# A change to a kernel

A Trainium2 kernel in raw Bass. Each change is traced through the code before it is run; then its result is given, and at the end why.

## The inputs

From the reference program:

~~~python
D_MODEL = 1024
BATCH = 1
SEQ = 256
DEPTH = 2
RET_HEADS = 4
RET_DK = 128
RET_DV = 128
RET_CHUNK = 128
ROPE_BASE = 10000.0
NSA_HEADS = 8
NSA_KV_GROUPS = 2
NSA_HPG = NSA_HEADS // NSA_KV_GROUPS
NSA_HD = 64
CMP_BLOCK = 32
CMP_STRIDE = 16
SLC_BLOCK = 64
N_SELECT = 8
FORCED_LOCAL = 2
FORCE_BONUS = 1.0e4
WINDOW = 512
Q_BLOCK = 128
HGRN_HEADS = 8
HGRN_DK = D_MODEL // HGRN_HEADS
HGRN_DV = D_MODEL // HGRN_HEADS
HGRN_CHUNK = 64
D_FF = -(-8 * D_MODEL // (3 * 256)) * 256
EPS = 1e-6
EVEN_SIZES = ([RET_HEADS * RET_DK] * 2 + [RET_HEADS * RET_DV] * 2 + [NSA_HEADS * NSA_HD]
              + [NSA_KV_GROUPS * NSA_HD] * 6 + [3 * NSA_HEADS])
EVEN_IN = sum(EVEN_SIZES)
EVEN_MIX = RET_HEADS * RET_DV + NSA_HEADS * NSA_HD
ODD_SIZES = [HGRN_HEADS * HGRN_DK] * 2 + [HGRN_HEADS * HGRN_DV] * 2
ODD_IN = sum(ODD_SIZES)
ODD_MIX = HGRN_HEADS * HGRN_DV
N_EVEN = (DEPTH + 1) // 2
N_ODD = DEPTH // 2
CHUNK = 64
N_A_LAYERS = DEPTH // 2
N_B_LAYERS = DEPTH - N_A_LAYERS
def setup_inputs(seed=0):
    out = dict(first_inputs(seed))
    for name, value in second_inputs(seed + 1).items():
        if name != "x":
            out[name + "_2"] = value
    return out
def setup_inputs(seed=0):
    import zlib
    import numpy as np
    out = dict(_drawn_inputs(seed))
    spreads = {}
    factors = {'cmp_pos_k': 8.0, 'a_subln_g_2': 8.0, 'b_rel_bias_2': 5.777}
    for name, (base, spread) in spreads.items():
        noise = np.random.default_rng([zlib.crc32(name.encode()), seed]).standard_normal(out[name].shape)
        drawn = base * np.exp(spread * noise) if base else spread * noise
        out[name] = __import__('jax').numpy.asarray(drawn.astype(out[name].dtype))
    for name, factor in factors.items():
        out[name] = (out[name] * factor).astype(out[name].dtype)
    return out
~~~

## The kernel

This version passes the check below. Parts that the changes do not touch are left out, as marked.

~~~python
import itertools
from collections import namedtuple
from contextlib import ExitStack
import numpy as np
import concourse.bass as bass
from concourse import mybir
ALU = mybir.AluOpType
ACT = mybir.ActivationFunctionType
X_AX = mybir.AxisListType.X
F = mybir.dt.float32
R = mybir.dt.float32r
B16 = mybir.dt.bfloat16
# ... lines 13 to 23 left out
C_ID, C_CM, C_KM, C_CMP, C_RC, C_RS, C_AC, C_AS = 0, 128, 384, 640, 672, 928, 1184, 1312
# ... lines 25 to 112 left out
NQ, N5, N6, RQ, RK, RV, RG = 0, 512, 1024, 1304, 1816, 2328, 2840
E_AT = [(NQ, 512), (N5, 512), (N6, 280), (RQ, 512), (RK, 512), (RV, 512), (RG, 512)]
# ... lines 115 to 140 left out
    for st in range(8):
# ... lines 142 to 181 left out
STREAM, UNITS, BEGIN = stream_and_units()
# ... lines 183 to 191 left out
FIRST = [UNITS[BEGIN[st]].chunk for st in range(8)]
def frees(kind, key):
    return {"QT": ("QC",), "TT": ("TC",), "CA": ("CG",), "SC": ("NO",) if key[0] == 0 and key[1] < 2 else ("WL",), "DC": ("NF",), "R1": ("R8",), "MT": ("ML",),
            "FB": ("FJ",), "GB": ("GF",), "T1": ("TA", "TV"), "H1": ("H5", "HA"), "O1": ("O3",), "KT": ("KA", "KV")}[kind]
def read_plan():
    plan, turn, lane, before, ends = {}, {}, {}, {}, {}
    count, holder = {}, {}
    for st, text in enumerate(PLAN):
# ... lines 200 to 217 left out
-1: -XT 0 0; -SQ 0 0; -XH 0 0; HI 0; -XL 0 0; -XT 0 1; LO 0; -XT 1 0
0: HI 1; -XH 0 1; -XT 1 1; -XL 0 1; -SQ 0 1; HI 2; -XH 1 0
1: -XL 1 0; HI 3; -XH 1 1; -XL 1 1; HI 4; -SQ 1 0; -SQ 1 1; -RS 0; HI 5
2: EV 0 0
3: -RS 1; EV 0 1
# ... lines 223 to 251 left out
49: TR 0 1 1; NW 2 1 1
50: CPV 2 1 1; CPA 2 1 1; CPA 0 1 1; EV 6 0; WH 2 1 0; TR 2 1 1; GS 0; NA 2 1 0
51: AV 0 1 1; AV 2 1 0; R2A 0; AV 2 1 1; R1 0 @2; NO 0 1 1; R2V 0; WL 2 1 0
53: R3 0; NA 2 1 1; WH 2 1 1; WL 2 1 1; R4 0; GS 1; EV 6 1; R1 1 @1
54: R2A 1; R2V 1; R6 0; GT 0; R7 0; R5 0; R3 1
55: GT 1; R4 1; R8 0
57: R6 1; R5 1; MT 2 @0
58: R7 1; R8 1; MH 2; ML 2
61: MT 3 @1
62: MH 3; ML 3
65: RES 0 0; XT 0 0; SQ 0 0; RES 1 0; XH 0 0
66: XL 0 0
68: XT 1 0; XH 1 0; XL 1 0
""",
"""
1: -RES 1 1; -RES 0 1; -SQ 0 1; -XT 0 1; -XH 0 1; -SQ 1 1
# ... lines 268 to 274 stand in the diff
16: HT 0 1; GX 1; HL 0 0; GA 1
17: SG 1; HT 0 0; HL 0 1; HH 0 1; UX 1; HU 1
18: HB 1; HW 1; GX 2; GA 2
19: SG 2; UX 2; HU 2
20: HB 2; HW 2; GX 3; GA 3
21: SG 3; UX 3; HU 3
22: HB 3; HW 3; GX 4; GA 4
23: SG 4; UX 4; HU 4
24: HB 4; HW 4; GX 5; GA 5
25: SG 5; UX 5; HU 5
26: HB 5; HW 5; GX 6; GA 6
27: SG 6; UX 6; HU 6
28: HB 6; HW 6; GX 7; GA 7
29: SG 7; UX 7; HU 7
30: HB 7; HW 7; GX 8; GA 8
31: SG 8; UX 8; HU 8
# ... lines 291 to 313 left out
70: RES 0 0; SQ 0 0; XT 0 0; XH 0 0; B3
72: XL 0 0
74: RES 0 1; SQ 0 1; XT 0 1
75: XH 0 1
77: XL 0 1
92: XT 1 0; RES 1 0; SQ 1 0
93: XH 1 0
94: XL 1 0; RS 0
95: SQ 1 1
""",
"""
1: -RES 1 1; -XT 1 1; -XH 1 1; -RS 1
# ... lines 326 to 334 left out
19: FA 1; H1 0 0 @0; T1 0 @2; TV 0; EV 2 0
20: H2 0 0
21: FD 1; TA 0; FE 1
22: EV 2 1
23: HA 0 0; FG 1; H2 0 1; H2 1 0; EV 3 0
25: H3 0 0; FF 1; H4 0 0
26: H1 0 1 @2; H1 1 0 @0
27: H5 0 0
28: FJ 1; H3 0 1; H1 1 1 @1
29: H3 1 0; H2 1 1
30: H4 0 1; H4 1 0; HA 0 1; H3 1 1; H5 0 1; HA 1 0; GB 0 @2; GC 0; EV 3 1; H4 1 1
31: H5 1 0
32: GF 0; FB 2 @2
33: HA 1 1; FA 2; H5 1 1
35: DB 0; FD 2
36: FE 2
38: H1 2 0 @1; H2 2 0; FF 2; T1 1 @0; TV 1; EV 4 0; FG 2; TA 1; EV 4 1
40: GC 1; HA 2 0; EV 5 0; H2 2 1; FJ 2; H2 3 0
43: H3 2 0; H4 2 0; GB 1 @2
44: H1 2 1 @0; H5 2 0; GF 1; H1 3 1 @1; H1 3 0 @2
45: H3 2 1; H3 3 0; H4 2 1; H2 3 1; HA 2 1
46: H5 2 1; O1 0 @0; H4 3 0; H4 3 1; H3 3 1; H5 3 1; H5 3 0
47: O2 0; HA 3 0; O3 0; HA 3 1; H1 4 0 @1; T1 2 @2; TV 2; MT 0 @0; H2 4 0; MH 0; TA 2; EV 5 1
49: ML 0; H3 4 0
50: H1 4 1 @0; FB 3 @2; H2 4 1; H4 4 0
51: H5 4 0; H3 4 1; HA 4 0; DB 1; FA 3; H1 5 0 @1
52: H2 5 0; H4 4 1; FD 3; EV 6 0; H3 5 0; FE 3
53: HA 4 1
54: H4 5 0; H5 4 1; H1 5 1 @0; HA 5 0; FF 3; H2 5 1; H5 5 0; FG 3
55: O1 1 @1; H3 5 1; O2 1; EV 6 1; H4 5 1; HA 5 1; TA 3; MH 1
56: T1 3 @2; FJ 3
57: H5 5 1; H1 6 0 @0; O3 1; MT 1 @1
# ... lines 367 to 374 stand in the diff
66: GF 3
67: O1 3 @1; MT 2 @0; O3 3; ML 2
69: ML 3; MH 3
71: MT 3 @1
75: RES 0 0; SQ 0 0; XT 0 0; RES 1 0
76: XH 0 0; XT 1 0; XL 0 0
79: RES 0 1; XH 1 0; XL 1 0; SQ 0 1
""",
"""
# ... lines 384 to 390 stand in the diff
17: SG 1; HT 0 1; HL 0 0; UX 1; HH 0 1; HL 0 1; HU 1
18: HB 1; HW 1; GX 2; GA 2
19: SG 2; UX 2; HU 2
20: HB 2; HW 2; GX 3; GA 3
21: SG 3; UX 3; HU 3
22: HB 3; HW 3; GX 4; GA 4
23: SG 4; UX 4; HU 4
24: HB 4; HW 4; GX 5; GA 5
25: SG 5; UX 5; HU 5
26: HB 5; HW 5; GX 6; GA 6
27: SG 6; UX 6; HU 6
28: HB 6; HW 6; GX 7; GA 7
29: SG 7; UX 7; HU 7
30: HB 7; HW 7; GX 8; GA 8
31: SG 8; UX 8; HU 8
32: HB 8; HW 8; GX 9; GA 9
33: SG 9; UX 9; HU 9
# ... lines 408 to 426 left out
72: SQ 0 0
74: RES 0 0; SQ 0 1
82: RES 0 1
91: RES 1 0; SQ 1 0
92: RS 0
94: AP 0 0; AP 1 0; XT 0 0; XH 0 0
95: XL 0 0; XT 1 0; XH 1 0; SQ 1 1; RES 1 1; RS 1
""",
"""
2: -XL 1 0; -AP 0 1; -XT 0 1; -XH 0 1; -AP 1 1
3: -XT 1 1; -XH 1 1; -XL 0 1
# ... lines 438 to 474 left out
56: ML 3; RES 0 0; MH 3
59: BN 0 0
60: RES 1 0; BN 1 0
61: AG 0; RS 0
62: AP 0 0; AP 1 0; XT 0 0; XH 0 0
63: XL 0 0; RES 1 1
""",
"""
0: -XT 1 0; -RES 0 1; -BN 1 1
1: -XH 1 0; -BN 0 1; -AG 1; -RS 1; -XL 1 0
2: -AP 0 1; -XT 0 1; -AP 1 1
3: -XT 1 1; -XH 0 1; -XL 0 1
4: -XL 1 1; -XH 1 1; SI 0 0
7: SI 0 1
11: HM 0 0
13: HH 0 0
16: GX 1; HM 0 1; HT 0 1; HL 0 0; GA 1
17: HT 0 0; SG 1; HH 0 1; HL 0 1; UX 1; HU 1
# ... lines 493 to 528 left out
70: RES 0 0; BN 0 0
74: RES 0 1
82: BN 0 1
85: TBM 1
92: RES 1 0; BN 1 0
93: AG 0; RS 0
94: AP 0 0; XT 0 0; XH 0 0
95: AP 1 0; XT 1 0; XL 0 0; RES 1 1
""",
"""
1: -BN 1 1; -XH 1 0
2: -AG 1; -RS 1; -XL 1 0; -AP 0 1; -AP 1 1; -XT 0 1
3: -XH 0 1; EV 0 0; -XL 0 1; -XT 1 1
4: -XH 1 1; -XL 1 1
# ... lines 543 to 567 left out
33: WL 2 1; MK 3 1; AV 2 0; AV 3 0; AV 2 1; SC 3 1 @0; NW 3 1; WL 3 0; RES 0 0
35: EX 3 1
42: TR 3 1; CPV 3 1; BN 0 0; RES 1 0; BN 1 0
43: CPA 3 1; AG 0; WH 3 1; WL 3 1; AV 3 1; AP 0 0
44: RS 0
45: AP 1 0; XT 0 0; XH 0 0
46: XL 0 0
47: RES 0 1; BN 0 1; XT 1 0
""",
"""
2: -RES 1 1; -BN 1 1; -XH 1 0; -AG 1; -XL 1 0; -RS 1; -AP 0 1; -AP 1 1; -XT 0 1
3: -XL 0 1; -XH 0 1; -XT 1 1
4: -XH 1 1; SI 0 0; -XL 1 1
7: SI 0 1
12: HM 0 0; HH 0 0
14: HL 0 0
16: GX 1; HT 0 0; HM 0 1; GA 1
17: HT 0 1; HH 0 1; HL 0 1; SG 1; UX 1; HU 1
# ... lines 586 to 619 left out
52: HB 18; HW 18; TBL
70: RES 0 0; BN 0 0
74: RES 0 1; BN 0 1
92: RES 1 0; BN 1 0; AG 0
93: RS 0
94: AP 0 0
95: AP 1 0; RES 1 1; BN 1 1; AG 1; RS 1; AP 0 1; AP 1 1
""",
]
class Tally:
    def __init__(self):
        self.n = 0
    def up(self):
        self.n += 1
        return 1
# ... lines 635 to 641 stand in the diff
    "CA": "compressed", "CB": "gelu_argument", "CE": "gelu_exp", "CD": "gelu_done", "CF": "compress_out",
    "CG": "compress_copied", "GD": "gates_clamped", "GE": "gates_ready", "SC": "scores", "MK": "scores_masked",
    "EX": "scores_exp", "RC": "sums_inverted", "TR": "weights_turned", "CPA": "weights_copied_act",
    "CPV": "weights_copied_dve", "AV": "attention_out", "NO": "attention_normed", "RO": "rotated",
    "R1": "ret_turned", "R2A": "ret_copied_act", "R2V": "ret_copied_dve", "R3": "ret_scores", "R4": "ret_decayed",
    "R5": "ret_out", "R6": "ret_stats", "R7": "ret_rstd", "R8": "ret_gated", "GS": "ret_gate_clamped",
    "GT": "ret_gate_sigmoid", "NW": "weights_normed", "NA": "branches_added", "WH": "turned_hi", "WL": "turned_lo", "MT": "mixed_turned", "MH": "mixed_hi", "ML": "mixed_lo",
    "B1": "bound_begun", "B2": "bound_exp", "B3": "bound_ready", "FB": "forget_clamped", "FA": "forget_softplus",
    "FD": "forget_bounded", "FE": "forget_logs", "FF": "forget_log", "FG": "forget_hi", "FJ": "forget_done",
    "GB": "gate_clamped", "GC": "gate_sigmoid", "GF": "gate_done", "T1": "heads_turned", "TA": "heads_copied_act",
    "TV": "heads_copied_dve", "H1": "decay_sums", "H2": "decays", "H3": "decayed", "H4": "level_scores",
    "H5": "scores_summed", "DB": "diagonal_placed", "HA": "scores_copied", "O1": "hgrn_out", "O2": "hgrn_rstd",
    "O3": "hgrn_gated", "KT": "qk_turned", "KA": "q_copied_a", "KV": "k_copied_a", "QX": "head_half_copied", "QA": "head_half_added", "DC": "diff_scores",
    "CB2": "diff_combined", "NQ": "diff_rstd", "NF": "diff_normed", "P1": "lam_products", "P2": "lam_exp",
    "P3": "lam_ready", "TBM": "bias_masked", "MB": "positions_placed",
}
def program(nc, a, out):
    ctx = ExitStack()
    with ctx:
# ... lines 661 to 676 left out
        CN = sb("CN", [128, NCONST], F, above)
        CP = sb("CP", [128, NCOLP], F, above)
        LC = sb("LC", [128, 2176], F, above)
        GB = LC[:, 0:2048].rearrange("p (g c) -> p g c", g=2)
# ... lines 681 to 690 left out
        QT = sb("QT", [128, 4, 256], F, e0)
# ... lines 692 to 705 left out
        HM = sb("HM", [128, 192], F, e1)
# ... lines 707 to 723 left out
        ones = sb("ones", [128, 128], F, ffn)
        spread = sb("spread", [128, 256], F, ffn)
# ... lines 726 to 728 left out
        S = {kind: sem(f"s_{name}") for kind, name in SIGNALS.items()}
        s_unit, s_hi, s_lo = sem("s_unit_done"), sem("s_w_hi"), sem("s_w_lo")
        s_dve, s_act, s_const, s_ones = sem("s_dve_own"), sem("s_act_own"), sem("s_eps_set"), sem("s_ones_set")
        d_raw = [sem(f"d_raw{i}") for i in range(NR)]
        d_id, d_cp, d_cn, d_ret, d_cw, d_hg, d_hn, d_par = [sem(f"d_{n}") for n in (
            "ident", "cols", "consts", "ret", "cmp_w", "hg", "hgrn_rows", "diff_rows")]
# ... lines 735 to 744 left out
        ident = CN[:, C_ID:C_ID + 128]
# ... lines 746 to 750 left out
        rstd = {(st, t): small(1) for st in range(-1, 8) for t in range(2)}
# ... lines 752 to 761 left out
        def nth(kind, *key):
            return TURN[kind, key]
# ... lines 764 to 812 left out
        def _(e):
# ... lines 814 to 823 left out
            def gb_rows(i):
                e.dma_start(GB[:, 0, :], a["lng"][D * i:D * i + D].partition_broadcast(128)).then_inc(d_ln[i], 16)
                e.dma_start(GB[:, 1, :], a["lnb"][D * i:D * i + D].partition_broadcast(128)).then_inc(d_ln[i], 16)
            first = {st: UNITS[BEGIN[st]].chunk for st in range(8)}
            def feed(c):
# ... lines 829 to 849 left out
                if c == first[1] + 14:
                    e.wait_ge(s_unit, BEGIN[1])
                    e.dma_start(HN[:, 0:D], a["lbl"].partition_broadcast(128)).then_inc(d_hn, 16)
                    e.dma_start(HN[:, D:D + 128], a["hng"].partition_broadcast(128)).then_inc(d_hn, 16)
                    e.dma_start(HM[:, :], a["hg"][:, 1152:1344]).then_inc(d_hn, 16)
                if c == first[3] + 12:
                    e.wait_ge(S["H5"], 16)
                    e.dma_start(GB[:, 0, :], a["fng"].partition_broadcast(128)).then_inc(d_fn, 16)
                if c == first[4] + 6:
                    e.wait_ge(s_unit, BEGIN[4])
                    e.dma_start(AG[:, 0:128], a["asg"].partition_broadcast(128)).then_inc(d_par, 16)
                    e.dma_start(AG[:, 128:384], a["alam"].partition_broadcast(128)).then_inc(d_par, 16)
                if c == first[4] + 12:
                    e.wait_ge(S["AP"], 4)
                    gb_rows(0)
                if c == first[5] + 16:
                    e.wait_ge(S["AP"], 8)
                    gb_rows(1)
                if c == first[6] + 12:
                    e.wait_ge(S["AP"], 12)
                    gb_rows(2)
                if c == first[7] + 16:
                    e.wait_ge(S["AP"], 16)
                    gb_rows(3)
            def bias_rows(p):
                if p < 2:
                    e.wait_ge(s_unit, BEGIN[5])
# ... lines 877 to 881 left out
            for st in range(8):
                for u in range(-1, BEGIN[st + 1] - BEGIN[st]):
# ... lines 884 to 886 left out
                    for c in SPLIT_AT.get(BEGIN[st] + u + 1, ()) if u >= 0 else ():
                        if c + 2 < len(STREAM):
                            feed(c + 2)
            for i, (b, t) in enumerate(((0, 0), (1, 0), (0, 1), (1, 1))):
                e.wait_ge(S["AP"], nth("AP", 7, b, t))
# ... lines 892 to 895 left out
        def _(e):
# ... lines 897 to 902 left out
            def product(i):
# ... lines 904 to 951 left out
                for j, kt in enumerate(u.kts):
# ... lines 953 to 955 left out
                    if final:
                        m.then_inc(s_unit, 1)
            def turned_product(u):
# ... lines 959 to 966 left out
                elif blk > 1:
                    e.wait_ge(S["HM" if part else "SI"], nth("HM" if part else "SI", st, 0, blk - 2))
                elif part == 0 and st < 4:
                    e.wait_ge(S["RV"], nth("RV", st))
# ... lines 971 to 976 left out
                m.then_inc(s_unit, 1)
# ... lines 978 to 980 left out
            def turned_heads(u):
                _, n = u.blk
                h, o = u.chunk % NH, head_bank(n)
                before = B_ORDER.index(("qk", n // 4)) - 1
                e.wait_ge(s_hi, u.chunk + 1)
                if n % 4 > 1:
                    half_added(n - 2)
                elif B_ORDER[before][0] == "qk":
                    half_added(4 * B_ORDER[before][1] + 2 + n % 4)
                else:
                    evicted(6, before, n % 4)
                for kt in u.kts:
                    e.matmul(o[:, :], whi[h][:, 128 * kt:128 * kt + 128], xx[:, kt, :], start=kt == 0, stop=False)
                e.wait_ge(s_lo, u.chunk + 1)
                for kt in u.kts:
                    m = e.matmul(o[:, 0:256], wlo[h][:, 128 * kt:128 * kt + 128], xx[:, kt, 0:256], start=False,
# ... lines 997 to 1002 stand in the diff
                for _ in range(n):
                    e.matmul(G[1][:, 0:128], PJ0[:, 0, 0:128], PJ0[:, 0, 0:128], start=True, stop=True)
            def x_turn(key):
                st, b, t = key
                if st < 0:
                    e.wait_ge(d_x[b, t], 16)
                    e.wait_ge(d_id, 16)
                elif norm_kind(st) == "gain":
                    e.wait_ge(S["RES"], nth("RES", *key))
                else:
                    e.wait_ge(S["AP"], nth("AP", *key))
                for k, of in LANE_END.get((st, t), ()) if st >= 0 and st % 2 == 0 else ():
                    e.wait_ge(S[k], nth(k, *of))
                for i in range(4):
                    m = e.transpose(A[t][:, 512 * b + 128 * i:512 * b + 128 * i + 128],
                                    X[:, t, 512 * b + 128 * i:512 * b + 128 * i + 128], ident)
# ... lines 1019 to 1021 left out
            def hidden_turn(key):
                st, b, t = key
                e.wait_ge(S["HM"], nth("HM", *key))
                for i in range(4):
                    m = e.transpose(A[t][:, 128 * i:128 * i + 128], sa[:, t, 128 * i:128 * i + 128], ident)
                m.then_inc(S["HT"], 1)
            def mixed_turn(key):
# ... lines 1029 to 1033 left out
                for t in range(2):
                    for i in range(2):
                        m = e.transpose(tile[:, 256 * i + 128 * t:256 * i + 128 * t + 128],
                                        MX[:, t, 256 * p + 128 * i:256 * p + 128 * i + 128], ident)
                m.then_inc(S["MT"], 1)
            def q_turn(key):
# ... lines 1040 to 1043 left out
                for i in range(4):
                    m = e.transpose(tile[:, 128 * i:128 * i + 128], PJ0[:, t, NQ + 128 * i:NQ + 128 * i + 128], ident)
                m.then_inc(S["QT"], 1)
            def keys_turn(key):
# ... lines 1048 to 1052 left out
                for t in range(2):
                    m = e.transpose(tile[:, 128 * t:128 * t + 128], PJ0[:, t, at:at + 128], ident)
# ... lines 1055 to 1107 left out
            def weights_turn(key):
# ... lines 1109 to 1116 left out
                for i in range(2 if key[0] == 4 else 4):
                    for b in range(nb):
                        m = e.transpose(tile[0:kp, (i * nb + b) * 128:(i * nb + b) * 128 + 128],
                                        s[:, 2 * i if key[0] == 4 else i, 128 * b:128 * b + kp], ident)
# ... lines 1121 to 1154 left out
            def ret_turn(key):
# ... lines 1156 to 1161 left out
                for i in range(2):
                    for q in range(2):
                        for t in range(2):
                            at = (RK if q else RQ) + 128 * (2 * hp + i)
                            o = 512 * i + 256 * q + 128 * t
                            m = e.transpose(tile[:, o:o + 128], PJ0[:, t, at:at + 128], ident)
# ... lines 1168 to 1178 left out
            def ret_out(key):
# ... lines 1180 to 1183 left out
                for i in range(2):
                    b, v = 512 * i, RV + 128 * (2 * hp + i)
# ... lines 1186 to 1191 left out
            def heads_turn(key):
# ... lines 1193 to 1196 left out
                for i in range(2):
                    for k in range(2):
                        for t in range(2):
                            at, o = 1024 * (u % 3) + (0 if k else 256) + 128 * i, 512 * i + 256 * k + 128 * t
                            m = e.transpose(tile[:, o:o + 128], PJ1[:, t, at:at + 128], ident)
                m.then_inc(S["T1"], 1)
            def decay_sums(key):
                _, h, t = key
                tile, _ = lane_of("H1", key)
                lh = slice(256 * (h // 2 % 2) + 128 * (h % 2), 256 * (h // 2 % 2) + 128 * (h % 2) + 128)
                lane_free("H1", key)
# ... lines 1208 to 1218 left out
                m.then_inc(S["H1"], 1)
            def level_scores(key):
                _, h, t = key
                tile, w = lane_of("H1", key)
                M, kq = w[0], QK[h % 2]
                e.wait_ge(S["H3"], nth("H3", *key))
# ... lines 1225 to 1242 left out
                m.then_inc(S["H4"], 1)
            def hgrn_out(key):
                _, u = key
                tile, _ = lane_of("O1", key)
                lane_free("O1", key)
# ... lines 1248 to 1259 left out
                m.then_inc(S["O1"], 1)
            def qk_turn(key):
# ... lines 1262 to 1266 left out
                for t in range(2):
                    for q in range(2):
                        for i in range(2):
                            o, at = (q * 2 + i) * 256 + 128 * t, 512 * p + 256 * q + 128 * i
                            m = e.transpose(tile[:, o:o + 128], PJ2[:, t, at:at + 128], ident)
                m.then_inc(S["KT"], 1)
            steps = {"XT": x_turn, "HT": hidden_turn, "RM": rstd_rows, "MT": mixed_turn, "QT": q_turn, "TT": keys_turn,
                     "CA": compress_in, "CF": compress_out, "TR": weights_turn, "AV": weighted, "R1": ret_turn,
                     "R3": ret_scores, "R5": ret_out, "T1": heads_turn, "H1": decay_sums, "H4": level_scores,
                     "O1": hgrn_out, "KT": qk_turn, "DC": pair_scores,
# ... lines 1277 to 1279 left out
            for st in range(8):
                for u in range(-1, BEGIN[st + 1] - BEGIN[st]):
                    if u >= 0:
                        product(BEGIN[st] + u)
                    for kind, key in PLACE.get((st, u), ()):
                        if kind in steps:
                            steps[kind](key)
        @block.vector
        def _(e):
# ... lines 1289 to 1294 left out
            def residual(key):
                st, b, t = key
                x, ps = X[:, t, 512 * b:512 * b + 512], G[b][:, 512 * t:512 * t + 512]
                e.wait_ge(s_unit, ENDS[st, ("o", b), t])
                if st in (1, 3):
                    e.wait_ge(S["RS"], nth("RS", st - 1, t))
                    e.scalar_tensor_tensor(out=x, in0=ps, scalar=rstd[st - 1, t], in1=x, op0=ALU.mult,
                                           op1=ALU.add).then_inc(S["RES"], 1)
                    return
                e.scalar_tensor_tensor(out=x if st < 4 else ps, in0=x, scalar=1.0 if st < 4 else ALPHA, in1=ps,
                                       op0=ALU.mult, op1=ALU.add).then_inc(S["RES"], 1)
            def x_lo(key):
                st, b, t = key
                sl = (slice(None), slice(4 * b, 4 * b + 4), slice(128 * t, 128 * t + 128))
                e.wait_ge(S["XH"], nth("XH", *key))
# ... lines 1310 to 1318 left out
            def layer_stats(key):
                st, b, t = key
                e.wait_ge(S["RES"], nth("RES", *key))
# ... lines 1322 to 1326 left out
            def apply_norm(key):
# ... lines 1328 to 1330 left out
                if norm_kind(st) == "final":
                    e.wait_ge(d_fn, 16)
                    e.wait_ge(S["RS"], nth("RS", st, t))
                    e.scalar_tensor_tensor(out=x, in0=x, scalar=rstd[st, t], in1=GB[:, 0, c], op0=ALU.mult,
                                           op1=ALU.mult).then_inc(S["AP"], 1)
                    return
                e.wait_ge(d_ln[st - 4], 32)
                e.wait_ge(S["AG"], nth("AG", st, t))
                e.scalar_tensor_tensor(out=ps, in0=ps, scalar=norm_mv[st, t][:, 0:1], in1=GB[:, 0, c],
                                       op0=ALU.subtract, op1=ALU.mult).then_inc(s_dve, dv.up())
                e.wait_ge(S["RS"], nth("RS", st, t))
                own()
                e.scalar_tensor_tensor(out=x, in0=ps, scalar=rstd[st, t], in1=GB[:, 1, c], op0=ALU.mult,
                                       op1=ALU.add).then_inc(S["AP"], 1)
            def gate_times_up(key):
                st, b, t = key
                s_, ps = sa[:, t, :], G[1][:, 512 * t:512 * t + 512]
                e.wait_ge(s_unit, ENDS[st, ("u", b), t])
                e.wait_ge(S["SI"], nth("SI", *key))
                e.tensor_tensor(s_, ps, s_, ALU.mult).then_inc(S["HM"], 1)
            def hidden_lo(key):
                st, b, t = key
# ... lines 1353 to 1366 stand in the diff
                e.wait_ge(S["GX"], nth("GX", *key))
                if st > 4:
                    e.tensor_tensor(o, o, sg[:, blk % 4, :], ALU.add).then_inc(S["GA"], 1)
                    return
                e.tensor_tensor(o, o, sg[:, blk % 4, :], ALU.add).then_inc(s_dve, dv.up())
                e.wait_ge(S["RV"], nth("RV", st))
                own()
                e.tensor_tensor(o, o, rows[:, :], ALU.mult).then_inc(S["GA"], 1)
            def hidden_made(key):
                st, blk = key
                o = turned_bank(key, 1)[:, 0:256]
                e.wait_ge(S["UX"], nth("UX", *key))
                e.tensor_tensor(o, o, su[:, blk % 4, :], ALU.add).then_inc(s_dve, dv.up())
                e.wait_ge(S["SG"], nth("SG", *key))
                own()
                e.tensor_tensor(o, o, sg[:, blk % 4, :], ALU.mult).then_inc(S["HU"], 1)
# ... lines 1383 to 1551 left out
            def rotate(key):
# ... lines 1553 to 1564 left out
                if st == 0:
                    e.wait_ge(d_cn, 16)
                    e.wait_ge(S["RS"], nth("RS", -1, t))
                if nth("RO", *key) > 1:
                    e.wait_ge(S["RO"], nth("RO", *key) - 1)
                e.wait_ge(s_unit, ENDS[st, blk, t])
                scale = rstd[-1, t] if st == 0 else 1.0
                e.scalar_tensor_tensor(out=y[:, :, 0:half], in0=ps[:, :, half:w], scalar=scale, in1=s0, op0=ALU.mult,
                                       op1=ALU.mult)
                e.scalar_tensor_tensor(out=y[:, :, half:w], in0=ps[:, :, 0:half], scalar=scale, in1=s1, op0=ALU.mult,
                                       op1=ALU.mult).then_inc(s_dve, dv.up())
                own()
                e.scalar_tensor_tensor(out=ps, in0=ps, scalar=scale, in1=co, op0=ALU.mult,
# ... lines 1578 to 1628 left out
            def ret_gate_clamp(key):
# ... lines 1630 to 1632 left out
                e.tensor_scalar(w1c[:, t, 0:512], G[0][:, 512 * t:512 * t + 512], rstd[-1, t], -80.0, ALU.mult,
# ... lines 1634 to 1687 left out
            def gate_clamp(key):
                _, u = key
                tile, _ = lane_of("GB", key)
                for k, of in BEFORE["GB", key]:
                    e.wait_ge(S[k], nth(k, *of))
                e.wait_ge(S["EV"], max(nth("EV", 2, H_BLOCK[u, 1], t) for t in range(2)))
                e.tensor_scalar(heads4(tile[:, 0:512], 2), both_halves(2, 1024 * (u % 3) + 768), -1.0, 80.0,
                                ALU.mult, ALU.min).then_inc(S["GB"], 1)
            def gate_done(key):
                _, u = key
                tile, _ = lane_of("GB", key)
                at = 1024 * (u % 3) + 768
                ng = HN[:, D:D + 128].unsqueeze(1).to_broadcast([128, 2, 128])
                e.wait_ge(S["GC"], nth("GC", *key))
# ... lines 1702 to 1705 left out
            def heads_copy(key):
# ... lines 1707 to 1709 left out
                if u:
                    e.wait_ge(S["H4"], max(nth("H4", 2, 2 * u - 1, t) for t in range(2)))
# ... lines 1712 to 1715 left out
            def decay_heads(key):
                _, h, t = key
                tile, w = lane_of("H1", key)
                kq = QK[h % 2]
                e.wait_ge(S["TV" if h % 2 else "TA"], nth("TV" if h % 2 else "TA", 2, h // 2))
                if h >= 4 and t == 0:
                    e.wait_ge(S["O1"], nth("O1", 2, h // 2 - 2))
                e.wait_ge(S["H2"], nth("H2", *key))
# ... lines 1724 to 1732 left out
                e.memset(tile[:, 0:128], 0.0).then_inc(S["H3"], 1)
            def sum_levels(key):
                _, h, t = key
                tile, w = lane_of("H1", key)
                if h >= 4:
                    e.wait_ge(S["DB"], nth("DB", 2, h // 2 - 2))
                e.wait_ge(S["H4"], nth("H4", *key))
                e.tensor_tensor(w[1][:, 0:192], tile[:, 512:704], HM[:, :], ALU.mult).then_inc(s_dve, dv.up())
                own()
                e.tensor_reduce(DG[:, 2 * (h % 4) + t, :], w[1][:, 0:192].rearrange("p (l c) -> p c l", c=32),
                                X_AX, ALU.add).then_inc(S["H5"], 1)
            def diagonal_blocks(key):
# ... lines 1745 to 1747 left out
                e.wait_ge(S["H5"], max(nth("H5", 2, 2 * u + i, t) for i in range(2) for t in range(2)))
                e.wait_ge(S["HA"], max(nth("HA", 2, 2 * u + i, t) for i in range(2) for t in range(2)))
# ... lines 1750 to 1753 left out
            def hgrn_gate(key):
                _, u = key
                tile, _ = lane_of("O1", key)
# ... lines 1757 to 1792 left out
            def lam_products(key):
                e.wait_ge(d_par, 32)
                for i in range(2):
                    m = e.tensor_tensor(AG[:, 128 + 128 * i:192 + 128 * i], AG[:, 128 + 128 * i:192 + 128 * i],
                                        AG[:, 192 + 128 * i:256 + 128 * i], ALU.mult)
                m.then_inc(s_dve, dv.up())
                e.tensor_scalar(AG[:, 0:128], AG[:, 0:128], 1.0 - LAM0, None, ALU.mult)
                own()
                for i in range(2):
                    m = e.tensor_reduce(lam[:, i:i + 1], AG[:, 128 + 128 * i:192 + 128 * i], X_AX, ALU.add)
                m.then_inc(S["P1"], 1)
            def lam_ready(key):
                e.wait_ge(S["P2"], 1)
                e.tensor_tensor(lam[:, 4:5], lam[:, 2:3], lam[:, 3:4], ALU.subtract).then_inc(s_dve, dv.up())
                own()
                e.tensor_scalar(lam[:, 5:6], lam[:, 4:5], LAM0, None, ALU.add).then_inc(S["P3"], 1)
# ... lines 1809 to 1815 stand in the diff
                     "RC": invert_sums, "CB2": diff_combine, "CPV": copy_weights, "NW": norm_weights, "NO": branch_sum, "NA": branches_added, "WL": turned_lo, "RO": rotate,
                     "R2V": ret_copy, "R4": ret_decay, "R6": ret_stats, "R8": ret_gate, "GS": ret_gate_clamp,
                     "B1": bound_begin, "B3": bound_ready, "FB": forget_clamp, "FD": forget_bound,
                     "FF": forget_log, "FJ": forget_done, "GB": gate_clamp, "GF": gate_done, "TV": heads_copy,
                     "H3": decay_heads, "H5": sum_levels, "DB": diagonal_blocks, "O3": hgrn_gate, "KV": k_copy, "QA": half_add, "NF": diff_norm,
                     "P1": lam_products, "P3": lam_ready}
            for st in range(8):
                for u in range(-1, BEGIN[st + 1] - BEGIN[st]):
                    for kind, key in PLACE.get((st, u), ()):
                        if kind in steps:
                            steps[kind](key)
        @block.scalar
        def _(e):
            ac = Tally()
            e.dma_start(CN[:, 0:128], a["consts"][:, 0:128]).then_inc(d_id, 16)
            e.dma_start(CP[:, :], a["cols"]).then_inc(d_cp, 16)
# ... lines 1832 to 1835 left out
            def rstd_of(to, ms, which, scale, done):
                e.activation(to, ms, ACT.Ln, scale=scale, bias=eps[:, which:which + 1]).then_inc(s_act, ac.up())
                own()
                e.activation(to, to, ACT.Exp, scale=-0.5).then_inc(done, 1)
            def sigmoid_of_clamped(ap, done, sign=1.0):
                e.activation(ap, ap, ACT.Exp, scale=sign).then_inc(s_act, ac.up())
# ... lines 1842 to 1844 left out
                e.activation(ap, ap, ACT.Exp, scale=-1.0).then_inc(done, 1)
            def split(c):
                n = STREAM[c][2]
                if c >= NH:
                    e.wait_ge(s_unit, CHUNK_ENDS[c - NH])
                e.wait_ge(d_raw[c % NR], 16 * (c // NR + 1))
                e.activation(whi[c % NH][:, 0:n], raw[c % NR][:, 0:n], ACT.Copy).then_inc(s_hi, 1)
            def evict(key):
# ... lines 1853 to 1855 left out
                if st < 4:
                    e.wait_ge(S["RS"], nth("RS", st - 1, t))
# ... lines 1858 to 1861 left out
                e.wait_ge(s_unit, ENDS[st, blk, t])
                e.activation(o, ps, ACT.Copy, scale=rstd[st - 1, t] if st < 4 else 1.0).then_inc(S["EV"], 1)
            def square(key):
# ... lines 1865 to 1868 left out
                else:
                    e.wait_ge(S["RES"], nth("RES", *key))
                if b:
                    e.wait_ge(S["SQ"], nth("SQ", st, 0, t))
                e.activation(junk, X[:, t, 512 * b:512 * b + 512], ACT.Square,
                             accum_out=norm_ms[st, t][:, b:b + 1]).then_inc(S["SQ"], 1)
            def norm_rstd(key):
                st, t = key
                if norm_kind(st) == "layer":
                    e.wait_ge(S["AG"], nth("AG", *key))
                    rstd_of(rstd[key], norm_mv[key][:, 1:2], 1, 1.0, S["RS"])
                else:
                    m = norm_ms[key]
                    e.wait_ge(S["SQ"], max(nth("SQ", key[0], b, key[1]) for b in range(2)))
                    e.activation(norm_sum[key], m[:, 0:1], ACT.Identity, bias=m[:, 1:2]).then_inc(s_act, ac.up())
                    own()
                    rstd_of(rstd[key], norm_sum[key], 0, 1.0 / D, S["RS"])
            def x_hi(key):
                st, b, t = key
                e.wait_ge(S["XT"], nth("XT", *key))
                if norm_kind(st) == "gain":
                    e.wait_ge(d_cp, 16)
                    for j in range(4):
                        at, kt = GAIN[st] + 4 * b + j, 4 * b + j
                        m = e.activation(xh[:, kt, 128 * t:128 * t + 128], A[t][:, 512 * b + 128 * j:512 * b + 128 * j + 128],
                                         ACT.Copy, scale=CP[:, at:at + 1])
                else:
# ... lines 1896 to 1901 stand in the diff
                    e.wait_ge(S["RS"], nth("RS", st - 1, t))
                e.wait_ge(s_unit, ENDS[st, ("g", b), t])
                e.activation(sa[:, t, :], G[0][:, 512 * t:512 * t + 512], ACT.Silu,
                             scale=rstd[st - 1, t] if st < 4 else 1.0).then_inc(S["SI"], 1)
            def hidden_hi(key):
                st, b, t = key
                e.wait_ge(S["HT"], nth("HT", *key))
                e.activation(hh[:, 0:4, 128 * t:128 * t + 128], heads4(A[t][:, 0:512], 4), ACT.Copy).then_inc(S["HH"], 1)
            def rstd_copy(key):
                e.wait_ge(S["RM"], nth("RM", *key))
                e.activation(rows[:, :], A[0][:, 512:768], ACT.Copy).then_inc(S["RV"], 1)
            def gate_rest(key):
                st, blk = key
                if blk > 4:
                    e.wait_ge(S["HU"], nth("HU", st, blk - 4))
                e.wait_ge(s_unit, ENDS[st, ("g", blk), 0])
                e.activation(sg[:, blk % 4, :], turned_bank(key, 0)[:, 256:512], ACT.Copy).then_inc(S["GX"], 1)
            def up_rest(key):
# ... lines 1920 to 1922 left out
                e.wait_ge(s_unit, ENDS[st, ("u", blk), 0])
                e.activation(su[:, blk % 4, :], turned_bank(key, 1)[:, 256:512], ACT.Copy).then_inc(S["UX"], 1)
# ... lines 1925 to 1928 left out
            def turned_hidden_hi(key):
                st, blk = key
                e.wait_ge(S["HU"], nth("HU", *key))
                e.activation(hh[:, blk + 3, :], turned_bank(key, 1)[:, 0:256], ACT.Copy).then_inc(S["HB"], 1)
            def mixed_hi(key):
# ... lines 1934 to 1936 left out
                e.activation(mh[:, 2 * p:2 * p + 2, :], heads4(tile[:, 0:512], 2), ACT.Copy).then_inc(S["MH"], 1)
            def turned_hi(key):
# ... lines 1939 to 1944 left out
                e.activation(mh[:, 2 * p:2 * p + 2, 128 * t:128 * t + 128], heads4(tile[:, 0:256], 2),
                             ACT.Copy).then_inc(S["WH"], 1)
            def q_copy(key):
# ... lines 1948 to 1950 left out
                e.activation(QT[:, :, 128 * t:128 * t + 128], heads4(tile[:, 0:512], 4), ACT.Copy,
                             scale=0.125).then_inc(S["QC"], 1)
            def keys_copy(key):
# ... lines 1954 to 1956 left out
                if k < 2:
                    for g in range(2):
                        src = tile[64 * g:64 * g + 64, 0:256]
                        e.activation(Z[0:64, 3 * k + g, :], src, ACT.Copy)
                        m = e.activation(Z[64:128, 3 * k + g, 0:255], src[:, 1:256], ACT.Copy)
                else:
                    m = e.activation(KT[:, k - 2, :], tile[:, 0:256], ACT.Copy)
# ... lines 1964 to 1981 left out
            def copy_weights(key):
# ... lines 1983 to 1986 left out
                e.activation(w[1][0:kp, 0:512], tile[0:kp, 0:512], ACT.Copy).then_inc(S["CPA"], 1)
            def ret_copy(key):
                tile, w = lane_of("R1", key)
                e.wait_ge(S["R1"], nth("R1", *key))
                e.activation(w[0][:, 0:512], tile[:, 0:512], ACT.Copy).then_inc(S["R2A"], 1)
# ... lines 1992 to 2001 left out
            def forget_softplus(key):
# ... lines 2003 to 2011 left out
                e.activation(l_, l_, ACT.Exp, scale=-1.0).then_inc(s_act, ac.up())
                own()
                e.activation(L, l_, ACT.Ln, bias=1.0).then_inc(S["FA"], 1)
            def forget_logs(key):
# ... lines 2016 to 2022 left out
                e.activation(m, q_, ACT.Exp, scale=-1.0).then_inc(S["FE"], 1)
            def forget_hi(key):
# ... lines 2025 to 2027 left out
                if u >= 2:
                    e.wait_ge(S["H1"], max(nth("H1", 2, 2 * (u - 2) + i, t) for i in range(2) for t in range(2)))
                e.wait_ge(S["FF"], nth("FF", *key))
                for half in range(2):
                    rows = slice(64 * half, 64 * half + 64)
                    e.activation(lf[half][rows, :, lc], heads4(tile[rows, 0:512], 2), ACT.Copy)
                e.activation(tile[:, 512:1024], w[1][:, 0:512], ACT.Exp, scale=-1.0).then_inc(S["FG"], 1)
            def gate_sigmoid(key):
                tile, _ = lane_of("GB", key)
                e.wait_ge(S["GB"], nth("GB", *key))
                sigmoid_of_clamped(tile[:, 0:512], S["GC"])
            def heads_copy(key):
                _, u = key
                tile, _ = lane_of("T1", key)
                if u:
                    e.wait_ge(S["H4"], max(nth("H4", 2, 2 * u - 2, t) for t in range(2)))
                e.wait_ge(S["T1"], nth("T1", *key))
                for to, src in heads_by_level(QK[0], tile[:, 0:512]):
                    m = e.activation(to, src, ACT.Copy)
                m.then_inc(S["TA"], 1)
            def decays(key):
                tile, _ = lane_of("H1", key)
                e.wait_ge(S["H1"], nth("H1", *key))
                e.activation(tile[:, :], tile[:, :], ACT.Exp).then_inc(S["H2"], 1)
            def scores_copy(key):
                _, h, t = key
                tile, _ = lane_of("H1", key)
                e.wait_ge(S["H4"], nth("H4", *key))
                m = e.activation(MX[:, t, 128 * h:128 * h + 128], tile[:, 0:128], ACT.Copy)
                if t == 1:
                    m = e.activation(HX[:, 128 * (h % 4):128 * (h % 4) + 128], tile[:, 128:256], ACT.Copy)
                m.then_inc(S["HA"], 1)
            def hgrn_rstd(key):
                _, u = key
                tile, w = lane_of("O1", key)
                e.wait_ge(S["O1"], nth("O1", *key))
# ... lines 2064 to 2069 left out
            def q_copy_a(key):
# ... lines 2071 to 2073 left out
                e.activation(QTa[:, 2 * p:2 * p + 2, :], heads4(tile[:, 0:512], 2), ACT.Copy,
                             scale=0.125).then_inc(S["KA"], 1)
            def half_copy(key):
                _, n = key
                e.wait_ge(s_unit, ENDS[6, ("h", n), 0])
                e.activation(head_rest(n), head_bank(n)[:, 256:512], ACT.Copy,
                             scale=0.125 if n % 4 < 2 else 1.0).then_inc(S["QX"], 1)
            def diff_rstd(key):
                tile, w = lane_of("DC", key)
                e.wait_ge(S["AV"], nth("AV", *key))
                for i in range(2):
                    m = e.activation(w[0][:, 128 * i:128 * i + 128], tile[:, 128 * i:128 * i + 128], ACT.Square,
                                     accum_out=dms[key][:, i:i + 1])
                m.then_inc(s_act, ac.up())
                own()
                rstd_of(dr[key], dms[key], 1, 1.0 / 128, S["NQ"])
            def lam_exp(key):
                e.wait_ge(S["P1"], 1)
# ... lines 2092 to 2098 stand in the diff
                     "B2": bound_exp, "FA": forget_softplus, "FE": forget_logs, "FG": forget_hi, "GC": gate_sigmoid,
                     "TA": heads_copy, "H2": decays, "HA": scores_copy, "O2": hgrn_rstd, "KA": q_copy_a, "QX": half_copy,
                     "NQ": diff_rstd, "P2": lam_exp, "TBL": exp_table, "HI": lambda key: split(key[1])}
            for st in range(8):
                for u in range(-1, BEGIN[st + 1] - BEGIN[st]):
                    for kind, key in PLACE.get((st, u), ()):
                        if kind in steps:
                            steps[kind](key)
                    for c in SPLIT_AT.get(BEGIN[st] + u + 1, ()) if u >= 0 else ():
                        split(c)
        @block.gpsimd
        def _(e):
            def lo(c):
                n = STREAM[c][2]
                short = CHUNK_STAGE[c] % 2 == 0 and c >= 8 or CHUNK_STAGE[c] % 2 and c < FIRST[CHUNK_STAGE[c]] + NH
# ... lines 2114 to 2128 left out
            for st in range(8):
                for u in range(-1, BEGIN[st + 1] - BEGIN[st]):
# ... lines 2131 to 2133 left out
                    for c in SPLIT_AT.get(BEGIN[st] + u + 1, ()) if u >= 0 else ():
# ... lines 2135 to 2177 left out
~~~

## The check

Each version is built for the chip and then run in the instruction-level simulator with its race detector on. The run must end, and the outputs must be finite and agree with the reference within bounds. A version can fail by a data race, a semaphore race, a deadlock, NaN or inf, wrong values, a read of memory that it has not written, or a refusal by the build. The simulator fills memory that was never written with NaN and refuses most reads of bytes that still belong to an earlier tile. The race detector takes semaphore waits and drains, with what follows from them, as order. Queue order serves between TensorE's matmuls and transposes, except in the row-tile case below; on another engine it does not order a compute instruction's write after an earlier compute instruction's read, whatever the distance. It also counts as data races, when nothing orders them, two engines on one PSUM bank and 32-partition quadrant, reads included; two matmuls from different row tiles of one tiling mode into one bank and quadrant; and two Pool instructions in which different Q7 cores both read or both write the same 16 partitions, the cores being counted from each operand's start partition. A wait on an engine's compute instruction covers its earlier compute instructions. Most reads of SBUF or PSUM bytes last written under another tensor's name are refused, padding included.

## Change 1, to the kernel above

~~~diff
--- before.py
+++ after.py
@@ -268,7 +268,7 @@
 2: -XT 1 1; -RS 1; -XL 0 1
 3: -XL 1 1; -XH 1 1
 7: -SQ 1 0; SI 0 1
-11: DR 0; -RS 0; SI 0 0; DR 1
+11: ON; DR 0; -RS 0; SI 0 0; DR 1
 13: RM; RV
 14: HM 0 0; HM 0 1
 15: HH 0 0
@@ -367,8 +367,8 @@
 58: TV 3
 59: H2 6 0; ML 1; DB 2; H1 6 1 @2; H3 6 0; H1 7 0 @1; H2 6 1
 60: H2 7 0; H3 6 1
-61: H4 6 0; H3 7 0; HA 6 0; H4 6 1; H4 7 0
-62: H5 6 1; H5 7 0; H5 6 0; GB 2 @0; HA 6 1; HA 7 0; H2 7 1; GC 2; H1 7 1 @1; EV 7 0; O1 2 @2
+61: H4 6 0; H3 7 0; HA 6 0; H4 6 1
+62: H4 7 0; H5 6 1; H5 7 0; H5 6 0; GB 2 @0; HA 6 1; HA 7 0; H2 7 1; GC 2; H1 7 1 @1; EV 7 0; O1 2 @2
 63: H3 7 1; EV 7 1; GF 2; H4 7 1
 64: H5 7 1; HA 7 1; GB 3 @0; O2 2; DB 3; O3 2; GC 3
 65: MH 2; O2 3
@@ -384,7 +384,7 @@
 1: -RES 1 1; -SQ 1 1; -XT 0 1; -XH 0 1
 2: -XT 1 1; -XH 1 1; -XL 0 1; -RS 1; -XL 1 1
 9: -SQ 1 0; SI 0 1
-10: -RS 0; DR 0; DR 1
+10: -RS 0; ON; DR 0; DR 1
 12: RM; RV
 14: SI 0 0; HM 0 1
 16: HM 0 0; GX 1; GA 1; HH 0 0; HT 0 0
@@ -635,7 +635,7 @@
 SIGNALS = {
     "EV": "block_evicted", "XT": "x_turned", "XH": "x_hi", "XL": "x_lo", "RES": "residual_added",
     "SQ": "squares_summed", "RS": "rstd_ready", "BN": "bn_stats", "AG": "bn_aggregated",
-    "AP": "norm_applied", "DR": "rstd_spread", "RM": "rstd_rows", "RV": "rstd_rows_copied", "GX": "gate_rest_copied",
+    "AP": "norm_applied", "DR": "rstd_spread", "ON": "spread_ones", "RM": "rstd_rows", "RV": "rstd_rows_copied", "GX": "gate_rest_copied",
     "UX": "up_rest_copied", "GA": "gate_summed",
     "SG": "turned_gate_silu", "HU": "hidden_made", "HB": "turned_hidden_hi", "HW": "turned_hidden_lo", "SI": "gate_silu", "HM": "gate_times_up", "HT": "hidden_turned", "HH": "hidden_hi",
     "HL": "hidden_lo", "QT": "q_turned", "QC": "q_copied", "TT": "keys_turned", "TC": "keys_copied",
@@ -997,6 +997,7 @@
                                  stop=kt == u.kts[-1])
                 m.then_inc(s_unit, 1)
             def rstd_rows(key):
+                e.wait_ge(S["ON"], nth("ON", key[0]))
                 e.wait_ge(S["DR"], max(nth("DR", key[0], t) for t in range(2)))
                 e.matmul(A[0][:, 512:768], ones[:, :], spread[:, :], start=True, stop=True).then_inc(S["RM"], 1)
             def keep_awake(n):
@@ -1353,14 +1354,10 @@
                 sl = (slice(None), slice(0, 4), slice(128 * t, 128 * t + 128))
                 e.wait_ge(S["HH"], nth("HH", *key))
                 e.tensor_tensor(hl[sl], heads4(A[t][:, 0:512], 4), hh[sl].bitcast(F), ALU.subtract).then_inc(S["HL"], 1)
-            def spread_rstd(key):
-                st, t = key
+            def ones_set(key):
+                st, = key
                 e.wait_ge(s_unit, BEGIN[st])
-                e.wait_ge(S["RS"], nth("RS", st - 1, t))
-                if nth("DR", *key) == min(nth("DR", st, i) for i in range(2)):
-                    e.memset(ones[:, :], 1.0)
-                e.tensor_scalar(spread[:, 128 * t:128 * t + 128], ident, rstd[st - 1, t], None, ALU.mult
-                                ).then_inc(S["DR"], 1)
+                e.memset(ones[:, :], 1.0).then_inc(S["ON"], 1)
             def gate_sum(key):
                 st, blk = key
                 o = turned_bank(key, 0)[:, 0:256]
@@ -1809,7 +1806,7 @@
             def first_lo(key):
                 e.wait_ge(s_hi, 1)
                 e.tensor_tensor(wlo[0][:, :], raw[0][:, :], whi[0][:, :].bitcast(F), ALU.subtract).then_inc(s_lo, 1)
-            steps = {"LO": first_lo, "RES": residual, "DR": spread_rstd, "GA": gate_sum, "HU": hidden_made,
+            steps = {"LO": first_lo, "RES": residual, "ON": ones_set, "GA": gate_sum, "HU": hidden_made,
                      "HW": turned_hidden_lo, "XL": x_lo, "BN": layer_stats,
                      "AG": layer_aggregate, "AP": apply_norm, "HM": gate_times_up, "HL": hidden_lo, "ML": mixed_lo,
                      "CB": gelu_argument, "CD": gelu_done, "CG": compress_copy, "GD": gates_clamp, "MK": mask_scores, "MB": place_positions,
@@ -1896,6 +1893,11 @@
                     m = e.activation(xh[:, 4 * b:4 * b + 4, 128 * t:128 * t + 128],
                                      heads4(A[t][:, 512 * b:512 * b + 512], 4), ACT.Copy)
                 m.then_inc(S["XH"], 1)
+            def spread_rstd(key):
+                st, t = key
+                e.wait_ge(s_unit, BEGIN[st])
+                e.wait_ge(S["RS"], nth("RS", st - 1, t))
+                e.activation(spread[:, 128 * t:128 * t + 128], ident, ACT.Copy, scale=rstd[st - 1, t]).then_inc(S["DR"], 1)
             def gate_silu(key):
                 st, b, t = key
                 if st < 4:
@@ -2092,7 +2094,7 @@
                 e.activation(lam[:, 2:4], lam[:, 0:2], ACT.Exp).then_inc(S["P2"], 1)
             def exp_table(key):
                 e.preload_act_table_set("natural_log_exp_and_others")
-            steps = {"EV": evict, "SQ": square, "RS": norm_rstd, "XH": x_hi, "SI": gate_silu, "HH": hidden_hi,
+            steps = {"EV": evict, "DR": spread_rstd, "SQ": square, "RS": norm_rstd, "XH": x_hi, "SI": gate_silu, "HH": hidden_hi,
                      "RV": rstd_copy, "GX": gate_rest, "UX": up_rest, "SG": turned_silu, "HB": turned_hidden_hi,
                      "MH": mixed_hi, "WH": turned_hi, "QC": q_copy, "TC": keys_copy, "CE": gelu_exp, "GE": gates_ready,
                      "EX": exp_scores, "CPA": copy_weights, "R2A": ret_copy, "R7": ret_rstd, "GT": ret_gate_sigmoid,
~~~

### Trace

**Step 1. The hunks in order.**
- Stage 1 plan, unit 11: `ON` is added in front. The rest stays `DR 0; -RS 0; SI 0 0; DR 1`.
- Stage 2 plan: `H4 7 0` moves from the end of unit 61 to the head of unit 62.
- Stage 3 plan, unit 10: `-RS 0; DR 0; DR 1` becomes `-RS 0; ON; DR 0; DR 1`.
- `SIGNALS`: new kind `ON`, one more semaphore.
- TensorE `rstd_rows`: an extra wait on `S["ON"]` before the matmul that reads `ones` and `spread` into `A[0][:, 512:768]`.
- VectorE: `spread_rstd` is removed, with its waits on `s_unit` and `S["RS"]`. `ones_set` keeps the memset of `ones` and the `s_unit` wait.
- VectorE step table: `DR` out, `ON` in.
- ScalarE: a new `spread_rstd` writes `spread` from `ident` with scale `rstd[st - 1, t]`, and increments `S["DR"]`.
- ScalarE step table: `DR` in.

**Step 2. `ON`: key and counts.** The token has no arguments, like `RM` and `RV`. For those the code uses `nth("RV", st)` and `key[0]`, so such a key is `(st,)`. `ones_set` unpacks `st, = key`, and `nth("ON", key[0])` looks up `("ON", (st,))`. Stage 1's `ON` is count 1 and stage 3's is count 2. One increment each comes from the memset, and TensorE waits for 1 and then 2. Only VectorE's table holds `ON`. The counts agree.

**Step 3. `ones` without the `RS` wait.** Does the memset lose an order against older users of those bytes? The placement list of `ffn` is left out, so the tensors underneath are unseen. What remains is `e.wait_ge(s_unit, BEGIN[st])`, which means every product of the earlier stages is complete, with whatever those products waited for. In stage 3 the previous `ones` was read by stage 1's `RM` matmul, on TensorE well before those units. No conflict appears in the printed lines, and the unseen layout is not guessed at.

**Step 4. Operands of the new activation.** `e.activation(spread[...], ident, ACT.Copy, scale=rstd[st - 1, t])` has a [128,128] fp32 SBUF input, a [128,128] fp32 SBUF output and a [128,1] scale. `evict` already uses Copy with `scale=rstd[...]`. The Trainium skill's ScalarE activation page gives func(scale * in + bias) with a per-partition pointer scale, so this yields the same diagonal matrix. `ident` is loaded under `d_id`; TensorE waits for that before the first `XT`, and ScalarE's `XH` waits on `XT`, so the bytes have landed in ScalarE's view. Each operand is legal.

**Step 5. Visibility of `rstd` on ScalarE.** Both writer and reader are now on one engine. Is the read covered by a wait? `rstd_of` ends in `e.activation(to, to, ACT.Exp, scale=-0.5).then_inc(done, 1)` with `done = S["RS"]`, and `spread_rstd` has `e.wait_ge(S["RS"], nth("RS", st - 1, t))`. The data is covered by that semaphore. What matters next is where the increment stands in ScalarE's own stream.

**Step 6. Stage 1, ScalarE's queue by hand.** The emission loop walks `for kind, key in PLACE.get((st, u), ())` and emits the kinds in ScalarE's table. A minus sign names the previous stage: stage 0's entry at -1 begins `-XT 0 0`, which is the key with st = -1. So in stage 1 `-RS 0` is `RS (0, 0)`.

The ScalarE kinds among the printed entries are:
- unit 1: `-SQ 0 1`, `-XH 0 1`, `-SQ 1 1`
- unit 2: `-RS 1`
- unit 3: `-XH 1 1`
- unit 7: `-SQ 1 0`, `SI 0 1`
- unit 11: `DR 0`, `-RS 0`, `SI 0 0`, `DR 1`

The `RS` increments before this point are `-RS 0` at stage 0 unit 1 (count 1), `-RS 1` at stage 0 unit 3 (count 2), and `-RS 1` at stage 1 unit 2 (count 3). `-RS 0` at unit 11 gives count 4.

`DR 0` in stage 1 executes `e.wait_ge(S["RS"], nth("RS", 0, 0))`, a wait for 4. On ScalarE the instruction that brings `S["RS"]` from 3 to 4 is `RS (0, 0)`, issued after `DR 0` in the same stream.

**Step 7. Can something else bring the count to 4?** Could `RS (0, 0)` stand earlier? It needs both squares of t = 0: `e.wait_ge(S["SQ"], max(nth("SQ", key[0], b, key[1]) for b in range(2)))`. `SQ (0, 1, 0)` stands at stage 1 unit 7, so it cannot come usefully before that. All stage 1 entries up to 11 are printed, and only unit 11 has it. `norm_rstd` is in ScalarE's table alone, so no other engine increments `S["RS"]`. Part of `read_plan` is left out; the printed loop and the lists show no sorting, and `SI 0 0`, which also waits on this `RS`, was placed behind it.

While `DR` sat on VectorE this order was harmless, since the two streams were independent. Now ScalarE waits for an increment that only its own later instruction makes.

**Step 8. What follows the stall.** `RS (0, 0)`, `SI 0 0`, and every later `split` (the writes of `whi`) never issue. TensorE waits in `rstd_rows` for `DR` and in products for `s_hi`; VectorE's `HM 0 0` waits for `SI`. Nothing releases ScalarE.

**Step 9. Stage 3.** At unit 10 the order is `-RS 0; ON; DR 0; DR 1`, with `-RS 1` at unit 2. Both increments precede both `DR`s on ScalarE, so the same move would run there, but execution does not reach it.

**Step 10. `H4 7 0`.** It moves behind product 62 on TensorE. `H4 6 1` still precedes it, and its consumers `H5 7 0` and `HA 7 0` are later in unit 62. `H3 7 0` at unit 61 precedes it. VectorE's and ScalarE's own sequences do not change. The body of `level_scores` and the `lane_free` rules are partly left out, but no printed line sets a need for it before product 62.

**Step 11. Weighing.** The `ones` order, the operands and the moved `H4` show no fault in the printed lines. The `DR 0` before `-RS 0` in stage 1 is certain on every schedule: a wait for 4 with three increments ahead of it, and the fourth behind it in the same queue. The forecast is that the run will stop in stage 1 with ScalarE stuck at `DR 0`, a deadlock.

Verdict before the run: it deadlocks (chance of passing: 3 in 100).

### Result

The version deadlocked.

~~~text
DeadlockException: Deadlock detected!
simulate(): machine quiescent with 52 timeline(s) still parked — deadlock:
  core 0 I-11997: parked on SemWait { wait: SyncWait { sync_type: semaphore, id: 106, ant_name: Some("s_rstd_ready"), wait_mode: sem_ge_imm, wait_value: Some(4), wait_reg: None }, receive_overhead_ns: 8 }
  core 0 I-14761: parked on SemWait { wait: SyncWait { sync_type: semaphore, id: 207, ant_name: Some("s_w_hi"), wait_mode: sem_ge_imm, wait_value: Some(46), wait_reg: None }, receive_overhead_ns: 35 }
[cut]
~~~

## Trying a fix

Step 6 found this: the parked wait on `s_rstd_ready` for 4 is ScalarE's `DR 0`, ahead of `-RS 0` in stage 1's unit 11. The `s_w_hi` wait for 46 follows from splits queued behind it. `-RS 0` must precede `DR 0`; stage 3 already does so.

~~~diff
--- before.py
+++ after.py
@@ -269,5 +269,5 @@
 3: -XL 1 1; -XH 1 1
 7: -SQ 1 0; SI 0 1
-11: ON; DR 0; -RS 0; SI 0 0; DR 1
+11: ON; -RS 0; DR 0; SI 0 0; DR 1
 13: RM; RV
 14: HM 0 0; HM 0 1
~~~

`-RS 0` needs only squares queued by unit 7, so the fourth increment now comes before `DR 0` waits for it. The order of the `RS` and `DR` keys, and so every count, is unchanged. The remaining risk is a fault that the stall hid: the memset of `ones` without its `RS` wait over unseen memory, or the moved `H4 7 0`. No printed line shows either, so a pass is likely. Chance of passing: 89 in 100.

The patched version passed the check.

The pass confirms the cause: with `-RS 0` ahead of `DR 0` the run ends and every check holds, though the patched version was not run on a chip. The patch cures the fault. It adds no wait and gives up no part of the change, since `DR 0` needs `-RS 0` first anyway. The `ON` split and the moved `H4 7 0` passed together with the rest; neither was tested alone.

## Why change 1 failed

The rule comes from the code: each engine issues its steps in plan order, so a `wait_ge` cannot be met by an increment that stands later in the same stream. Before the change, `DR` in VectorE's table kept the plan's order harmless. A chip would hang too: the code gives that wait no other source, and the Trainium skill's hang-debugging page lists unsatisfiable semaphore waits as a cause of hangs.

The trace in hindsight. The forecast was right. Step 6 decided it, with step 7 excluding another source of the fourth increment. The message's value of 4 bears out step 6's count. The patch only exchanges two entries of the plan, so its pass supports step 7's reading that the left-out part of `read_plan` does not reorder them. Step 8 is too sure of where the other engines stop: TensorE can be parked at only one of the two waits it names, `gate_times_up` waits for `s_unit` before `SI`, and the message names no engine. The verdict does not rest on that step. Steps 3 and 10 rested partly on left-out lines: the layout under `ones`, and `level_scores` with `lane_free`. The patched version keeps both the separate `ones_set` without the `RS` wait and the moved `H4 7 0`, and it passed, so neither brings a fault that the check finds. That run also went through stage 3 with `DR` on ScalarE, as step 9 forecast.

To carry over. When a step moves to another engine in a plan shared by all engines, list that engine's steps in order and check that no semaphore value the moved step waits for depends on a later step of the same engine, directly or through another engine.
